# The sync engine's paced loading of the second modulation weights and the first two W_OUT slots: part order and gating

A Trainium2 kernel in raw Bass, reviewed for correctness before it was run.

## The reference

~~~python
import math
import jax, jax.numpy as jnp
from jax import lax
import numpy as np
D_MODEL = 1024
BATCH = 1
SEQ = 512
DEPTH = 1
CTX_LEN = 256
GRID_W = 64
D_MIX = D_MODEL
D_CONV = D_MIX // 2
D_RWKV = D_MIX - D_CONV
RWKV_HEAD = 64
RWKV_HEADS = D_RWKV // RWKV_HEAD
W_LORA = 64
A_LORA = 64
G_LORA = 128
N_DIR = 2
D_FF = ((8 * D_MODEL // 3 + 127) // 128) * 128
PROJ = 3 * D_CONV + 3 * D_RWKV + W_LORA + A_LORA + G_LORA
RMS_EPS = 1e-6
GN_EPS = 64e-5
DECAY_SCALE = math.exp(-0.5)
def rms_norm(x, g):
    xf = x.astype(jnp.float32)
    y = xf * lax.rsqrt(jnp.mean(xf * xf, axis=-1, keepdims=True) + RMS_EPS)
    return (y * g.astype(jnp.float32)).astype(x.dtype)
def modulate(h, shift, scale):
    return h * (1 + scale) + shift
def split_proj(p):
    sizes = (D_CONV, D_CONV, D_CONV, D_RWKV, D_RWKV, D_RWKV, W_LORA, A_LORA, G_LORA)
    idx = [int(i) for i in np.cumsum(sizes)[:-1]]
    return jnp.split(p, idx, axis=-1)
def shortconv1d(u, w):
    up = jnp.pad(u, ((0, 0), (1, 1), (0, 0)))
    return up[:, :-2] * w[0] + up[:, 1:-1] * w[1] + up[:, 2:] * w[2]
def dwconv_grid(u, w, b, rows, cols):
    bsz, t, ch = u.shape
    img = u.reshape(bsz, rows, cols, ch)
    out = lax.conv_general_dilated(img, w[:, :, None, :].astype(u.dtype), (1, 1), "SAME",
                                   dimension_numbers=("NHWC", "HWIO", "NHWC"),
                                   feature_group_count=ch)
    return out.reshape(bsz, t, ch) + b
def to_heads(t):
    return t.astype(jnp.float32).reshape(t.shape[0], t.shape[1], RWKV_HEADS, RWKV_HEAD)
def wkv_scan(state0, r, decay, kk, b, v, k, reverse):
    def step(S, inp):
        r_t, w_t, kk_t, b_t, v_t, k_t = inp
        sa = jnp.einsum("bhvk,bhk->bhv", S, kk_t)
        S = (S * w_t[:, :, None, :] - sa[..., None] * b_t[:, :, None, :]
             + v_t[..., None] * k_t[:, :, None, :])
        return S, jnp.einsum("bhvk,bhk->bhv", S, r_t)
    xs = tuple(jnp.swapaxes(t, 0, 1) for t in (r, decay, kk, b, v, k))
    S, ys = lax.scan(step, state0, xs, reverse=reverse)
    return S, jnp.swapaxes(ys, 0, 1)
def rwkv_scans(r, k, v, w_lo, a_lo, lp, init):
    kk = to_heads(k * lp["k_k"])
    kk = kk * lax.rsqrt(jnp.maximum(jnp.sum(kk * kk, axis=-1, keepdims=True), 1e-24))
    rh, vh = to_heads(r), to_heads(v)
    y_sum = None
    finals = []
    for d in range(N_DIR):
        decay = jnp.exp(-DECAY_SCALE * jax.nn.sigmoid(lp["w0"][d] + jnp.tanh(w_lo) @ lp["w_up"][d]))
        a = jax.nn.sigmoid(lp["a0"][d] + a_lo @ lp["a_up"][d])
        k_d = k * (1 + (a - 1) * lp["k_a"])
        state, y = wkv_scan(init[d], rh, to_heads(decay), kk, kk * to_heads(a), vh, to_heads(k_d),
                            reverse=(d == 1))
        y_sum = y if y_sum is None else y_sum + y
        finals.append(state)
    return y_sum, finals
def rwkv_output(y, r, k, v, g_lo, lp):
    bsz, t = y.shape[:2]
    mu = jnp.mean(y, axis=-1, keepdims=True)
    var = jnp.mean(jnp.square(y - mu), axis=-1, keepdims=True)
    yn = ((y - mu) * lax.rsqrt(var + GN_EPS)).reshape(bsz, t, D_RWKV) * lp["ln_g"] + lp["ln_b"]
    bonus = jnp.sum(to_heads(r) * to_heads(k) * lp["r_k"].astype(jnp.float32), axis=-1, keepdims=True) * to_heads(v)
    gate = jax.nn.sigmoid(g_lo) @ lp["g_up"]
    return ((yn + bonus.reshape(bsz, t, D_RWKV)) * gate).astype(r.dtype)
def mixer_block(h, lp, init, need_output):
    cb, cc, cx, r, k, v, w_lo, a_lo, g_lo = split_proj(h @ lp["w_in"])
    y, finals = rwkv_scans(r, k, v, w_lo, a_lo, lp, init)
    if not need_output:
        return None, finals
    y_conv = cb * shortconv1d(cc * cx, lp["conv_a_w"])
    y_rwkv = rwkv_output(y, r, k, v, g_lo, lp)
    return jnp.concatenate([y_conv, y_rwkv], axis=-1) @ lp["w_out"], finals
def conv_ffn(h, lp, rows, cols):
    gate, val = jnp.split(h @ lp["ffn_w_up"], 2, axis=-1)
    gate = dwconv_grid(gate, lp["ffn_conv_w"], lp["ffn_conv_b"], rows, cols)
    return (jax.nn.silu(gate) * val) @ lp["ffn_w_down"]
def first_inputs(seed: int = 0) -> dict:
    key = jax.random.key(seed)
    ks = jax.random.split(key, 32)
    L, D = DEPTH, D_MODEL
    def nrm(k, shape, s):
        return jax.random.normal(k, shape, jnp.float32) * s
    return {
        "x": nrm(ks[0], (BATCH, SEQ, D), 1.0),
        "c": nrm(ks[1], (BATCH, D), 1.0),
        "ctx": nrm(ks[2], (BATCH, CTX_LEN, D), 1.0),
        "c_ctx": nrm(ks[3], (D,), 1.0),
        "ada_w": nrm(ks[4], (L, D, 6 * D), 0.5 * D ** -0.5),
        "ada_b": nrm(ks[5], (L, 6 * D), 0.01),
        "norm1_g": 1.0 + nrm(ks[6], (L, D), 0.1),
        "norm2_g": 1.0 + nrm(ks[7], (L, D), 0.1),
        "w_in": nrm(ks[8], (L, D, PROJ), D ** -0.5),
        "conv_a_w": nrm(ks[9], (L, 3, D_CONV), 3 ** -0.5),
        "rw_w0": nrm(ks[10], (L, N_DIR, D_RWKV), 0.5),
        "rw_w_up": nrm(ks[11], (L, N_DIR, W_LORA, D_RWKV), 0.5 * W_LORA ** -0.5),
        "rw_a0": nrm(ks[12], (L, N_DIR, D_RWKV), 0.5),
        "rw_a_up": nrm(ks[13], (L, N_DIR, A_LORA, D_RWKV), 0.5 * A_LORA ** -0.5),
        "rw_k_k": 0.85 + nrm(ks[14], (L, D_RWKV), 0.05),
        "rw_k_a": 1.0 + nrm(ks[15], (L, D_RWKV), 0.05),
        "rw_r_k": nrm(ks[16], (L, RWKV_HEADS, RWKV_HEAD), 0.1),
        "rw_g_up": nrm(ks[17], (L, G_LORA, D_RWKV), G_LORA ** -0.5),
        "rw_ln_g": 1.0 + nrm(ks[18], (L, D_RWKV), 0.1),
        "rw_ln_b": nrm(ks[19], (L, D_RWKV), 0.01),
        "w_out": nrm(ks[20], (L, D_MIX, D), D_MIX ** -0.5),
        "ffn_w_up": nrm(ks[21], (L, D, 2 * D_FF), D ** -0.5),
        "ffn_conv_w": nrm(ks[22], (L, 3, 3, D_FF), 1.0 / 3.0),
        "ffn_conv_b": nrm(ks[23], (L, D_FF), 0.01),
        "ffn_w_down": nrm(ks[24], (L, D_FF, D), D_FF ** -0.5),
        "final_g": 1.0 + nrm(ks[25], (D,), 0.1),
    }
def first_block(x, c, ctx, c_ctx, ada_w, ada_b, norm1_g, norm2_g, w_in, conv_a_w,
              rw_w0, rw_w_up, rw_a0, rw_a_up, rw_k_k, rw_k_a, rw_r_k, rw_g_up, rw_ln_g, rw_ln_b,
              w_out, ffn_w_up, ffn_conv_w, ffn_conv_b, ffn_w_down, final_g):
    bsz = x.shape[0]
    rows = x.shape[1] // GRID_W
    zero_state = jnp.zeros((bsz, RWKV_HEADS, RWKV_HEAD, RWKV_HEAD), jnp.float32)
    for l in range(DEPTH):
        last = l == DEPTH - 1
        lp = {
            "w_in": w_in[l], "conv_a_w": conv_a_w[l], "w0": rw_w0[l], "w_up": rw_w_up[l],
            "a0": rw_a0[l], "a_up": rw_a_up[l], "k_k": rw_k_k[l], "k_a": rw_k_a[l],
            "r_k": rw_r_k[l], "g_up": rw_g_up[l], "ln_g": rw_ln_g[l], "ln_b": rw_ln_b[l],
            "w_out": w_out[l], "ffn_w_up": ffn_w_up[l], "ffn_conv_w": ffn_conv_w[l],
            "ffn_conv_b": ffn_conv_b[l], "ffn_w_down": ffn_w_down[l],
        }
        mod = jax.nn.silu(c) @ ada_w[l] + ada_b[l]
        sh1, sc1, g1, sh2, sc2, g2 = [m[:, None, :] for m in jnp.split(mod, 6, axis=-1)]
        csh1, csc1, cg1, csh2, csc2, cg2 = jnp.split(jax.nn.silu(c_ctx) @ ada_w[l] + ada_b[l], 6, axis=-1)
        hc = modulate(rms_norm(ctx, norm1_g[l]), csh1, csc1)
        out_c, ctx_states = mixer_block(hc, lp, (zero_state, zero_state), not last)
        hx = modulate(rms_norm(x, norm1_g[l]), sh1, sc1)
        out_x, _ = mixer_block(hx, lp, ctx_states, True)
        x = x + g1 * out_x
        hx = modulate(rms_norm(x, norm2_g[l]), sh2, sc2)
        x = x + g2 * conv_ffn(hx, lp, rows, GRID_W)
        if not last:
            ctx = ctx + cg1 * out_c
            hc = modulate(rms_norm(ctx, norm2_g[l]), csh2, csc2)
            ctx = ctx + cg2 * conv_ffn(hc, lp, 1, ctx.shape[1])
    return rms_norm(x, final_g)
MIX_WIDTH = D_MODEL
HG_HEADS = 4
HG_DK = 128
HG_DV = 128
HG_KEY_WIDTH = HG_HEADS * HG_DK
HG_VAL_WIDTH = HG_HEADS * HG_DV
HG_CHUNK = 64
ATT_HEADS = 8
ATT_KV_HEADS = 2
ATT_GROUP = ATT_HEADS // ATT_KV_HEADS
ATT_HD = 64
ATT_Q_WIDTH = ATT_HEADS * ATT_HD
ATT_KV_WIDTH = ATT_KV_HEADS * ATT_HD
WINDOW = 128
ATT_BLOCK = 128
HG_COLS = 2 * HG_KEY_WIDTH + 2 * HG_VAL_WIDTH
ATT_COLS = ATT_Q_WIDTH + 2 * ATT_KV_WIDTH
IN_COLS = HG_COLS + ATT_COLS
D_FF_2 = 2816
CONV_W = 3
EPS = 1e-6
def rmsnorm(x, w, eps=EPS):
    xf = x.astype(jnp.float32)
    inv = lax.rsqrt(jnp.mean(xf * xf, axis=-1, keepdims=True) + eps)
    return (xf * inv * w.astype(jnp.float32)).astype(x.dtype)
def hgrn2_chunkwise(q, k, v, log_f):
    B, S, H, DK = q.shape
    DV = v.shape[-1]
    n = S // HG_CHUNK
    def to_chunks(a):
        return a.astype(jnp.float32).reshape(B, n, HG_CHUNK, H, a.shape[-1]).transpose(1, 0, 3, 2, 4)
    qc, kc, vc, gc = to_chunks(q), to_chunks(k), to_chunks(v), to_chunks(log_f)
    causal = jnp.tril(jnp.ones((HG_CHUNK, HG_CHUNK), dtype=bool))[:, :, None]
    def step(state, inp):
        qi, ki, vi, gi = inp
        b = jnp.cumsum(gi, axis=2)
        rel = b[:, :, :, None, :] - b[:, :, None, :, :]
        decay = jnp.exp(jnp.where(causal, rel, -jnp.inf))
        scores = jnp.einsum('bhtk,bhsk,bhtsk->bhts', qi, ki, decay)
        intra = jnp.einsum('bhts,bhsv->bhtv', scores, vi)
        inter = jnp.einsum('bhtk,bhkv->bhtv', qi * jnp.exp(b), state)
        b_last = b[:, :, -1:, :]
        new_state = state * jnp.exp(b_last)[:, :, 0, :, None] + jnp.einsum(
            'bhsk,bhsv->bhkv', ki * jnp.exp(b_last - b), vi)
        return new_state, intra + inter
    state0 = jnp.zeros((B, H, DK, DV), jnp.float32)
    _, out = lax.scan(step, state0, (qc, kc, vc, gc))
    return out.transpose(1, 0, 3, 2, 4).reshape(B, S, H, DV)
def sliding_window_attention_with_sinks(q, k, v, sinks):
    B, S = q.shape[0], q.shape[1]
    nb = S // ATT_BLOCK
    scale = 1.0 / math.sqrt(ATT_HD)
    qb = q.astype(jnp.float32).reshape(B, nb, ATT_BLOCK, ATT_KV_HEADS, ATT_GROUP, ATT_HD)
    def band_keys(a):
        ap = jnp.pad(a.astype(jnp.float32), ((0, 0), (ATT_BLOCK, 0), (0, 0), (0, 0)))
        ap = ap.reshape(B, nb + 1, ATT_BLOCK, ATT_KV_HEADS, ATT_HD)
        return jnp.concatenate([ap[:, :-1], ap[:, 1:]], axis=2)
    kb, vb = band_keys(k), band_keys(v)
    scores = jnp.einsum('bnqhgd,bnkhd->bnhgqk', qb, kb) * scale
    qi = jnp.arange(ATT_BLOCK)[:, None]
    kj = jnp.arange(2 * ATT_BLOCK)[None, :]
    dist = qi + ATT_BLOCK - kj
    band = (dist >= 0) & (dist < WINDOW)
    key_pos = jnp.arange(nb)[:, None] * ATT_BLOCK + jnp.arange(2 * ATT_BLOCK)[None, :] - ATT_BLOCK
    mask = band[None] & (key_pos >= 0)[:, None, :]
    scores = jnp.where(mask[None, :, None, None], scores, -jnp.inf)
    sink = sinks.astype(jnp.float32).reshape(ATT_KV_HEADS, ATT_GROUP)[None, None, :, :, None, None]
    m = jnp.maximum(jnp.max(scores, axis=-1, keepdims=True), sink)
    p = jnp.exp(scores - m)
    denom = jnp.sum(p, axis=-1, keepdims=True) + jnp.exp(sink - m)
    out = jnp.einsum('bnhgqk,bnkhd->bnqhgd', p / denom, vb)
    return out.reshape(B, S, ATT_HEADS * ATT_HD)
def causal_depthwise_conv(a, w, b):
    C = a.shape[-1]
    y = lax.conv_general_dilated(
        a, w[:, None, :].astype(a.dtype), window_strides=(1,), padding=[(CONV_W - 1, 0)],
        dimension_numbers=('NWC', 'WIO', 'NWC'), feature_group_count=C)
    return y + b.astype(a.dtype)
def second_inputs(seed: int = 0) -> dict:
    key = jax.random.key(seed)
    ks = jax.random.split(key, 16)
    f32 = jnp.float32
    nrm = lambda k, shape, s: jax.random.normal(k, shape, f32) * s
    return {
        "x": jax.random.normal(ks[0], (BATCH, SEQ, D_MODEL), f32),
        "norm_mix_w": 1.0 + nrm(ks[1], (DEPTH, D_MODEL), 0.02),
        "w_in": nrm(ks[2], (DEPTH, D_MODEL, IN_COLS), D_MODEL ** -0.5),
        "b_attn": nrm(ks[3], (DEPTH, ATT_COLS), 0.02),
        "lb_logits": nrm(ks[4], (DEPTH + 1, HG_KEY_WIDTH), 0.1),
        "hg_norm_w": 1.0 + nrm(ks[5], (DEPTH, HG_DV), 0.02),
        "sinks": nrm(ks[6], (DEPTH, ATT_HEADS), 0.5),
        "w_out": nrm(ks[7], (DEPTH, MIX_WIDTH, D_MODEL), MIX_WIDTH ** -0.5),
        "norm_ffn_w": 1.0 + nrm(ks[8], (DEPTH, D_MODEL), 0.02),
        "w_gate": nrm(ks[9], (DEPTH, D_MODEL, D_FF_2), D_MODEL ** -0.5),
        "w_up": nrm(ks[10], (DEPTH, D_MODEL, D_FF_2), D_MODEL ** -0.5),
        "conv_w": nrm(ks[11], (DEPTH, CONV_W, D_FF_2), CONV_W ** -0.5),
        "conv_b": nrm(ks[12], (DEPTH, D_FF_2), 0.02),
        "w_down": nrm(ks[13], (DEPTH, D_FF_2, D_MODEL), D_FF_2 ** -0.5),
        "final_norm_w": 1.0 + nrm(ks[14], (D_MODEL,), 0.02),
    }
def second_block(x, norm_mix_w, w_in, b_attn, lb_logits, hg_norm_w, sinks, w_out,
              norm_ffn_w, w_gate, w_up, conv_w, conv_b, w_down, final_norm_w):
    B, S, _ = x.shape
    lb_all = jnp.cumsum(jax.nn.softmax(lb_logits.astype(jnp.float32), axis=0), axis=0)[:DEPTH]
    h = x
    for l in range(DEPTH):
        u = rmsnorm(h, norm_mix_w[l])
        proj = u @ w_in[l]
        hq, hf, hi, hg, att = jnp.split(
            proj, [HG_KEY_WIDTH, 2 * HG_KEY_WIDTH, 2 * HG_KEY_WIDTH + HG_VAL_WIDTH, HG_COLS], axis=-1)
        lb = lb_all[l]
        f = lb + (1.0 - lb) * jax.nn.sigmoid(hf.astype(jnp.float32))
        log_f = jnp.log(f).reshape(B, S, HG_HEADS, HG_DK)
        k_hg = (1.0 - f).reshape(B, S, HG_HEADS, HG_DK)
        q_hg = hq.astype(jnp.float32).reshape(B, S, HG_HEADS, HG_DK) * (HG_DK ** -0.5)
        v_hg = hi.reshape(B, S, HG_HEADS, HG_DV)
        o_hg = hgrn2_chunkwise(q_hg, k_hg, v_hg, log_f)
        o_hg = rmsnorm(o_hg, hg_norm_w[l]).reshape(B, S, HG_VAL_WIDTH)
        o_hg = (o_hg * jax.nn.silu(hg.astype(jnp.float32))).astype(h.dtype)
        att = att + b_attn[l]
        aq, ak, av = jnp.split(att, [ATT_Q_WIDTH, ATT_Q_WIDTH + ATT_KV_WIDTH], axis=-1)
        o_att = sliding_window_attention_with_sinks(
            aq.reshape(B, S, ATT_HEADS, ATT_HD),
            ak.reshape(B, S, ATT_KV_HEADS, ATT_HD),
            av.reshape(B, S, ATT_KV_HEADS, ATT_HD),
            sinks[l]).astype(h.dtype)
        mix = jnp.concatenate([o_hg, o_att], axis=-1)
        h = h + mix @ w_out[l]
        v = rmsnorm(h, norm_ffn_w[l])
        gate = causal_depthwise_conv(v @ w_gate[l], conv_w[l], conv_b[l])
        h = h + (jax.nn.silu(gate) * (v @ w_up[l])) @ w_down[l]
    return rmsnorm(h, final_norm_w)
def setup_inputs(seed=0):
    out = dict(first_inputs(seed))
    for name, value in second_inputs(seed + 1).items():
        if name != "x":
            out[name + "_2"] = value
    return out
def reference(
    x, c, ctx, c_ctx, ada_w, ada_b, norm1_g, norm2_g, w_in, conv_a_w, rw_w0, rw_w_up, rw_a0,
    rw_a_up, rw_k_k, rw_k_a, rw_r_k, rw_g_up, rw_ln_g, rw_ln_b, w_out, ffn_w_up, ffn_conv_w,
    ffn_conv_b, ffn_w_down, final_g, norm_mix_w_2, w_in_2, b_attn_2, lb_logits_2, hg_norm_w_2,
    sinks_2, w_out_2, norm_ffn_w_2, w_gate_2, w_up_2, conv_w_2, conv_b_2, w_down_2,
    final_norm_w_2,
):
    x = first_block(
        x, c, ctx, c_ctx, ada_w, ada_b, norm1_g, norm2_g, w_in, conv_a_w, rw_w0, rw_w_up, rw_a0,
        rw_a_up, rw_k_k, rw_k_a, rw_r_k, rw_g_up, rw_ln_g, rw_ln_b, w_out, ffn_w_up, ffn_conv_w,
        ffn_conv_b, ffn_w_down, final_g,
    )
    return second_block(
        x, norm_mix_w_2, w_in_2, b_attn_2, lb_logits_2, hg_norm_w_2, sinks_2, w_out_2,
        norm_ffn_w_2, w_gate_2, w_up_2, conv_w_2, conv_b_2, w_down_2, final_norm_w_2,
    )
_drawn_inputs = setup_inputs
def setup_inputs(seed=0):
    import zlib
    import numpy as np
    out = dict(_drawn_inputs(seed))
    spreads = {}
    factors = {'ctx': 3.706,
     'c_ctx': 8.0,
     'rw_w_up': 3.573,
     'rw_k_k': 8.0,
     'rw_k_a': 5.677,
     'rw_ln_g': 3.886,
     'rw_ln_b': 8.0,
     'ffn_conv_b': 8.0,
     'b_attn_2': 3.978,
     'hg_norm_w_2': 5.973,
     'sinks_2': 8.0,
     'norm_ffn_w_2': 3.902,
     'conv_b_2': 5.795,
     'final_norm_w_2': 2.865}
    for name, (base, spread) in spreads.items():
        noise = np.random.default_rng([zlib.crc32(name.encode()), seed]).standard_normal(out[name].shape)
        drawn = base * np.exp(spread * noise) if base else spread * noise
        out[name] = __import__('jax').numpy.asarray(drawn.astype(out[name].dtype))
    for name, factor in factors.items():
        out[name] = (out[name] * factor).astype(out[name].dtype)
    return out
~~~

## The kernel before

This version passed the check below.

Parts that the change does not touch are left out, as marked.

~~~python
from contextlib import ExitStack
import numpy as np
import concourse.bass as bass
from concourse import mybir
F32 = mybir.dt.float32
F32R = mybir.dt.float32r
U32 = mybir.dt.uint32
ALU = mybir.AluOpType
ACT = mybir.ActivationFunctionType
AX = mybir.AxisListType
P = 128
D = 1024
KB = D // P
TX = 512
TC = 256
TT = TC + TX
DFF = 2816
FB = DFF // P
HALF = FB // 2
GRID_W = 64
GRID_H = TX // GRID_W
DECAY = float(np.exp(-0.5))
EPS = 1e-6
GN_EPS = 64e-5
HD = 64
L = 64
NJ = 4
NCC, NCX = TC // L, TX // L
NC = NCC + NCX
LEVELS = 6
HC = 128
NH = 4
NB = TX // HC
NQ = 8
HLEV = 7
LOW = 32
NHB = NH * NB
VEC = {}
# ... lines 39 to 45 left out
NVEC = _n
CON = {}
# ... lines 48 to 52 left out
NCON = _n
AT_LEVEL = CON["maskw"][0]
NFIRST = CON["maskw"][0]
NLEVEL = 6 * LOW
def constants():
# ... lines 58 to 82 left out
    for name, a in (("maskw", maskw), ("masky1", masky1)):
        put(name, both(np.stack(a, 1)))
    put("masks", np.concatenate([np.stack([np.stack((kr, nr)[::1 - 2 * half], 1) for nr, kr in zip(masknr, maskkr)], 1)
                                 for half in range(2)]))
    reset = np.ones((NJ, L))
    reset[:, 0] = 0
# ... lines 89 to 92 left out
    c[:, NCON:] = np.tile(level.transpose(2, 0, 1).reshape(LOW, NLEVEL), (P // LOW, 1))
# ... lines 94 to 99 left out
RING = 2
STAGES = (("ADA1", 8, 1), ("W_IN", 8, 2), ("W_INB", 1, 3), ("W_INC", 4, 4), ("ADA2", 16, 1), ("W_OUT", 4, 2),
          ("UP1", FB, 2), ("DOWN1", 16, 1), ("W_IN2", 11, 2), ("W_OUT2", 4, 2), ("UP2", FB, 2), ("DOWN2", 16, 1))
SLOT, DONE = {}, []
_n = _g = 0
for _name, _slots, _per in STAGES:
    SLOT[_name] = _g
    for _ in range(_slots):
        _n += _per
        DONE.append(_n)
    _g += _slots
PARTS = 4
PACED = range(SLOT["ADA2"] + 2, SLOT["W_OUT"] + 2)
LANDED, _count = [], [0, 0]
for _g in range(_g):
    if _g >= SLOT["W_IN"]:
        _count[_g % 2] += PARTS if _g in PACED else 1
    LANDED.append(_count[_g % 2])
WHOLE = ("ADA1", "ADA2")
PIECE, FREED = {}, []
_n = 0
for _name, _slots, _per in STAGES:
    PIECE[_name] = _n
    for _ in range(_slots):
# ... lines 124 to 126 left out
        else:
            FREED.append(("product", DONE[len(FREED)]))
def in_pairs(eng, n, body, peel=False):
    first = 0
# ... lines 131 to 139 left out
def two_blocks(nc, xT, ctxT, vec, con, band, w8, w11, lora, gup, outT):
    with ExitStack() as ctx:
        def sb(name, shape, dt=F32):
            return ctx.enter_context(nc.sbuf_tensor(name, shape, dt))
        s = {}
        def sem(*names):
            for name in names:
                s[name] = ctx.enter_context(nc.semaphore(name))
        banks = [ctx.enter_context(nc.psum_tensor(f"bank{b}", [P, 512], F32)) for b in range(8)]
        x = sb("x", [P, KB, TX])
        v = sb("v", [P, NVEC])
        k_ = sb("k_", [P, NCON])
        ring = sb("ring", [P, RING, 2 * KB * P])
        mod = sb("mod", [P, 6 * KB, 2])
        gains = sb("gains", [P, 3, KB])
# ... lines 155 to 158 left out
        NARENA = 41792
        def overlay(name, at, dt, *shape):
            assert at + int(np.prod(shape)) <= NARENA
            with nc.sbuf_tensor(f"{name}_from", [P, at], F32) if at else ExitStack():
                with nc.sbuf_tensor(name, [P, *shape], dt) as a:
# ... lines 164 to 254 left out
        NSUM = 5
# ... lines 256 to 267 left out
        AS, AV = Area(at_scan), Area(4 * TT)
        class Scan:
# ... lines 270 to 274 left out
            def rest(self, d):
                A = AS if d else AV
# ... lines 277 to 303 left out
        yst_wide, yc, ysq, y_free, y_free2, y_free3, y_rwkv = (A3.take(4, TX) for _ in range(7))
        yst_wide = yst_wide.rearrange("p b (j t) -> p b j t", j=NJ)
        yst = rstd_c[:, 8:8 + 8 * NJ].rearrange("p (b j h) -> p b j h", b=4, j=NJ)
        gate_gain = rT
        y_means = [banks[b] for b in (0, 3, 4, 7)]
        gate_banks = [banks[b] for b in (1, 5, 2, 6)]
        assert (staged, A3.at) == (at_n, at_s + 7 * 4 * TX)
        A4 = Area(0, ffn_sb)
        pad = [A4.take(GRID_H + 2, GRID_W + 2) for _ in range(2)]
        pad1 = [a.rearrange("p y x -> p (y x)")[:, 0:TX + 2] for a in pad]
        conv = [A4.take(TX) for _ in range(2)]
        silu = [A4.take(TX) for _ in range(2)]
        tap_w = [A4.take(10) for _ in range(2)]
        h_2 = Area(at_h).take(KB, TX)
        A5 = Area(0)
        qh, kh, vv, g2, aq = (A5.take(4, TX) for _ in range(5))
        ak, av = A5.take(TX), A5.take(TX)
        S_2, S_3 = A5.take(NH, HC), A5.take(NH, HC)
        assert A5.at == at_z
        Z = [A5.take(NHB * HC) for _ in range(2)]
        cum = A5.take(4, TX)
        sT, qe = A5.take(4, TX), A5.take(4, TX)
        assert A5.at == at_h
        S_in = [None, Area(at_w + 2 * KB * P).take(NH, HC), S_2, S_3]
        A6 = Area(at_mix)
        v_tok2, k_tok2 = A6.take(4, TX), A6.take(4, TX)
        diag = A6.take(NHB * LOW)
        band_sb = A6.take(2 * HC)
        vat = A6.take(NB, HC)
        lbv, oml = A6.take(4), A6.take(4)
        e_last, st2 = A6.take(NH, NB), A6.take(NHB)
        small = [[A6.take(4) for _ in range(5)] for _ in range(4)]
        hreset = diag
        og, sqg = vv, Area(at_z + NHB * HC).take(4, TX)
        pp = [Area(1024 * u).take(2, 2, 2 * HC) for u in range(4)]
        pT = [Area(at_z + 2 * NHB * HC + 1024 * u).take(2, 2, 2, HC) for u in range(2)]
        MIXED = (4, 5, 0, 1, 2, 3, 6, 7)
        MIX_HIGH = 5 * KB
        root_banks = [banks[b] for b in (3, 2, 0, 3)]
        def flat2(a):
            return a.rearrange("p h t -> p (h t)")
        def blocks16(a, t=HC):
            return a.rearrange("p (b t) -> p b t", t=t)
        def keys_of(i):
            return slice(0 if i else HC, 2 * HC)
        sem("x_in", "ctx_in", "vec_in", "con_in", "lora_in", *(f"ada_in{g}" for g in range(KB)), "slot_in0", "slot_in1")
        sem("product", "taken")
        sem("silu_c", "ada_row", "ada_turned", "mod", "squares", "square_sum", "mean_sq", "root", "root_mm", "sq_acc", "normed")
        sem("w_hi", "w_lo", "pair_half", "w_part", "h_f", "h_hi", "act_hi", "act_lo")
        sem("silu_pad", "head_sq", "head_sum", "head_rec", "head_root", "low_tanh", "conv_ready", "presets", "val_out",
            "z_mm", "gate", "pre_mm", "pre_out")
        sem("y_mean", "y_centred", "y_root_mm", "g_sig", "gate_mm", "gate_gain", "gate_bonus", "mixed")
        per_scan = ("cum", "pe", "einv", "kt", "rt", "bh", "kd", "kh", "nk_mm", "nk", "tok_mm", "tok", "Sp",
                    "gu_mm", "gu", "ds_mm", "S", "y_mm", "y_out", "nx_mm", "w", "dx_mm", "X", "Y1", "Y")
        for d in range(2):
            sem(*(f"{n}{d}" for n in per_scan))
        sem("pad_S")
        sem("pads_clean", "gate_in", "first_tap", "conv", "silu", "val_free")
        sem("masks_in", "lb", "forget", "cum_f", "cum_scan", "keys_hg", "g_silu", "pads2")
        sem("h_d", "h_e", "h_z", "h_mm", "h_s", "h_t", "h_ec", "h_qe", "h_v_mm", "h_v", "h_k_mm", "h_k", "h_ds", "h_S",
            "h_o_mm", "h_o", "h_r_mm", "h_n")
        sem("a_s_mm", "a_ds", "a_p", "a_es", "a_pn", "a_v_mm", "a_v", "a_t_mm", "a_t", "a_o_mm", "a_o")
        sem("mix2", "out")
        sem("dve_step", "act_step", "pool_step")
        class Steps:
            def __init__(self, eng, name):
                self.eng, self.sem, self.n, self.per, self.i = eng, s[name], 0, 0, 0
            def do(self, ins):
                ins.then_inc(self.sem, 1)
                self.n += 1
            def last(self, but=0):
                self.eng.wait_ge(self.sem, self.n - but + self.per * self.i)
            def loop(self, i, per):
                self.i, self.per, self.at = i, per, self.n
            def end(self, turns):
                assert self.n - self.at == self.per, (self.n - self.at, self.per)
                self.n = self.at + self.per * turns
                self.per = self.i = 0
        def slot_view(g, blocks=2 * KB):
            return ring[:, g % 2, 0:blocks * P].rearrange("p (k m) -> p k m", m=P)
        def slot_ready(eng, g, i):
            eng.wait_ge(s[f"slot_in{g % 2}"], 16 * LANDED[g] + 16 * i)
        PARTED = {"W_OUT": 0, "UP1": 1, "W_IN2": 2, "W_OUT2": 3}
        HALF_K = (slice(0, KB // 2), slice(KB // 2, KB))
        def place(d, n):
            if n < NCC:
                return n * L if d == 0 else TC - L - n * L
            return TC + (n - NCC) * L if d == 0 else TT - L - (n - NCC) * L
        def side(a, l, e):
            return a.rearrange("p (b e s) -> p b e s", e=2, s=1 << l - 1)[:, :, e, :]
        def sides(a, l, e):
            return a.rearrange("p j (b e s) -> p (j b) e s", e=2, s=1 << l - 1)[:, :, e, :]
        HALVES = (slice(0, HD), slice(HD, P))
        def head(r):
            return r.start // HD
        def across(r):
            return HALVES[1 - head(r)]
        def values(d, n):
            c = place(d, n) // L
            return v_c[:, c] if c < NCC else v_x[:, c - NCC]
        def keys_at(d, q):
            if q < NCC or q % 2:
                return scans[d].bk
            return kT[:, :, 2 * L * d:2 * L * d + 2 * L].rearrange("p j (e t) -> p j e t", e=2)
        def scores_at(d, q):
            if q < NCC:
                return scans[d].nk[:, q % 2]
            return scans[d].nk[:, (q + 2) % 3] if (q + 2) % 3 < 2 else nk_third[d]
        def keys_made(d, q):
            return gates[:, d, 0, place(d, q - 1) // L] if q else scans[0].tok[:, 2 * d:2 * d + 2].rearrange("p j e t -> p (j e) t")
        def value_bank(c):
            return banks[(6, 7, 2, 3)[(c + 1) % 4]]
        def met(n):
            return NCC - 1 - n if n < NCC else 2 * NCC + NCX - 1 - n
        bank = [banks[0:4], banks[4:8]]
        def four(b, at, w, of=None):
            return b[:, at:at + NJ * (of or w)].rearrange("p (j t) -> p j t", j=NJ)[:, :, 0:w]
        st, table_at = rstd_c[:, 0:8], rstd_c[:, 8:9]
        sums_a = [banks[4 + b][:, 0:1] for b in range(4)]
        sums_x = [banks[b][:, 0:1] for b in range(4)]
        sums_b = [banks[2][:, 0:1], banks[3][:, 0:1], banks[0][:, 0:1], banks[2][:, 1:2]]
        rr = rstd[:, :]
        FIRST = SLOT["W_IN"]
        TAKEN_IN = 35
        block = ctx.enter_context(nc.Block())
        @block.sync
        def _(sp):
            def load(g, i, src, at, used):
                if used is not None:
                    sp.wait_ge(s[used[0]], used[1])
                if src is w8:
                    to = ring[:, g % 2, :].rearrange("p (c n) -> p c n", c=2)
                    ap = w8[bass.ds(2 * at + 4 * i, 2)].rearrange("c p n -> p c n")
                else:
                    to = ring[:, g % 2, 0:HALF * P]
                    ap = w11[bass.ds(at + 2 * i, 1)].rearrange("c p n -> p (c n)")
                sp.dma_start(to, ap).then_inc(s[f"slot_in{g % 2}"], 16)
            def load_stage(name, src, at, begun=0):
                g = SLOT[name]
                _, n, per = next(st for st in STAGES if st[0] == name)
                for u in range(begun, min(2, n)):
                    load(g + u, 0, src, at + u, FREED[g + u - 2] if g > FIRST else None)
                if n > 3:
                    with sp.Fori(1, n // 2) as i:
                        for u in range(2):
                            by, n0 = FREED[g + u]
                            step = FREED[g + u + 2][1] - n0
                            load(g + u, i, src, at + u, (by, n0 - step + step * i))
                if n > 2 and n % 2:
                    load(g, n // 2, src, at, FREED[g + n - 3])
            def pace(m, u, e):
                if m < NCC - 2:
                    return m, 2 * (3 + 2 * u) + e
                return (m, 2 * 5 + e) if u == 0 else (m + 1, 2 * 2 + e)
            def load_paced(g, at, m, u):
                sp.wait_ge(s["product"], DONE[g - 2])
                to = ring[:, g % 2, :].rearrange("p (c n) -> p c n", c=2)
                for e in range(PARTS):
                    step, l = pace(m, u, e)
                    sp.wait_ge(s[("nx_mm0", "dx_mm0")[l % 2]], 5 * step + l // 2 - 1)
                    c, half = e // 2, slice(KB * P // 2 * (e % 2), KB * P // 2 * (e % 2 + 1))
                    sp.dma_start(to[:, c, half], w8[2 * at + c][:, half]).then_inc(s[f"slot_in{g % 2}"], 16)
            sp.dma_start(v[:, :], vec).then_inc(s["vec_in"], 16)
            def load_ada(first, last):
                for g in range(first, last):
                    sp.dma_start(ada_w[g].rearrange("p e k m -> p e (k m)"),
                                 w8[0:2 * KB].rearrange("(e k) p n -> p e k n", e=2)[:, :, g]).then_inc(s[f"ada_in{g}"], 16)
            sp.dma_start(k_[:, 0:NFIRST], con[:, 0:NFIRST]).then_inc(s["con_in"], 16)
            sp.dma_start(x[:, :, :], xT).then_inc(s["x_in"], 16)
            load_ada(0, 1)
            load(FIRST, 0, w8, 8, None)
            load_ada(1, KB)
            sp.dma_start(ctx_sb, ctxT).then_inc(s["ctx_in"], 16)
            load_stage("W_IN", w8, 8, 1)
            sp.dma_start(k_[:, NFIRST:NCON], con[:, NFIRST:NCON]).then_inc(s["masks_in"], 16)
            sp.wait_ge(s["product"], DONE[SLOT["W_IN"] - 1])
            for k, r in enumerate(HALVES):
                for d in range(2):
                    sp.dma_start(up[d][r].rearrange("p j t -> p (j t)"),
                                 lora[r].rearrange("p (d k n) -> p d k n", d=2, k=2)[:, d, k]).then_inc(s["lora_in"], 16)
            load_stage("W_INB", w8, 16)
            load_stage("W_INC", w8, 17)
            g = SLOT["ADA2"]
            for u in range(2):
                load(g + u, 0, w8, 21 + u, FREED[g + u - 2])
            for m in range(8):
                for u in range(2):
                    g = PACED[2 * m + u]
                    load_paced(g, 21 + g - SLOT["ADA2"], m, u)
            sp.wait_ge(s["bh0"], 2 * NCC)
            sp.dma_start(gup_sb, gup).then_inc(s["lora_in"], 16)
            load_stage("W_OUT", w8, 37, 2)
            load_stage("UP1", w8, 41)
            load_stage("DOWN1", w11, 0)
            for n, slot in enumerate((2, 3, 0, 1, 4, 5, 10, 8, 9, 6, 7)):
                g = SLOT["W_IN2"] + n
                load(g, 0, w8, 63 + slot, FREED[g - 2])
                if n == 3:
                    sp.dma_start(band_sb, band[:, 1, :]).then_inc(s["masks_in"], 16)
                    sp.dma_start(k_[:, AT_LEVEL:AT_LEVEL + NLEVEL], con[:, NCON:]).then_inc(s["masks_in"], 16)
            load_stage("W_OUT2", w8, 74)
            load_stage("UP2", w8, 78)
            load_stage("DOWN2", w11, 16)
            for k in range(0, KB, 2):
                sp.wait_ge(s["normed"], 8 * KB + k)
                sp.dma_start(outT[:, k:k + 2], x[:, k:k + 2, :]).then_inc(s["out"], 16)
            sp.wait_ge(s["out"], 16 * KB // 2)
        @block.tensor
        def _(pe):
            mm = nc.tensor.matmul
            def narrow(out, w, moving, **flags):
                for c in range(0, P, 32):
                    last = mm(out[c:c + 32], w[:, c:c + 32], moving, tile_position=(0, c), **flags)
                return last
            def ada_rows(w, out):
                for k in range(2):
                    for q in range(4):
                        last = mm(out[32 * q:32 * q + 32, :].rearrange("r (c m) -> r c m", c=2), siluc[:, 2 * q + k, :],
                                  w[:, :, 2 * q + k, :], start=k == 0, stop=k == 1, tile_position=(0, 32 * q))
                last.then_inc(s["product"], 1)
            def ada_sums(g):
                pe.wait_ge(s["ada_row"], g + 1)
                for e in range(2):
                    at = 2 * P * (g % 2) + P * e
                    last = narrow(banks[4 + g % 4][:, 2 * P + 2 * e:2 * P + 2 * e + 2], ada_row[:, g // 2, at:at + P], quarters,
                                  start=True, stop=True)
                last.then_inc(s["ada_turned"], 1)
            def sum_squares(sq, sums, count, first=0):
                for k in range(first, KB):
                    pe.wait_ge(s["squares"], count + k + 1)
                    last = blocks_summed(sums, sq[:, k, :], k == first, k == KB - 1 and not first)
                return last
            def blocks_summed(sums, src, first, last):
                for b, to in enumerate(sums):
                    ins = narrow(to, src[:, P * b:P * b + P], ones[:, 0:1], start=first, stop=last)
                return ins
            def sum_rest(acc, count):
                pe.wait_ge(s["sq_acc"], 1 + count)
                blocks_summed(sums_a, acc, True, False)
            def sum_last(sq, count):
                pe.wait_ge(s["squares"], count)
                blocks_summed(sums_a, sq, False, True).then_inc(s["square_sum"], 1)
            def root_spread(bank, at, blocks=4):
                for b in range(blocks):
                    last = nc.tensor.transpose(bank[:, P * b:P * b + P], st[:, at + b:at + b + 1].broadcast_to([P, P]), ident)
                last.then_inc(s["root_mm"], 1)
            def of_block(a, k):
                return a[k // 4][:, k % 4, :] if isinstance(a, list) else a[:, k, :]
            def split_product(out, w, n, hi, lo, k0, first, last, when=None, second=None):
                for k in range(n):
                    if when is not None:
                        pe.wait_ge(s[when[0]], when[1] + k + 1)
                    if second is not None and k == KB // 2:
                        pe.wait_ge(s["w_lo"], second)
                    for m, (a, b) in enumerate(((0, lo), (1, hi), (0, hi))):
                        ins = mm(out, w[:, a, k, :], of_block(b, k0 + k),
                                 start=first and k == 0 and m == 0, stop=last and k == n - 1 and m == 2)
                ins.then_inc(s["product"], 1)
            def paired_block(outs, ws, hi, lo, normed, k, parted=True):
                pe.wait_ge(s["normed"], normed + k + 1)
                for c, (out, w) in enumerate(zip(outs, ws)):
                    for m, (a, b) in enumerate(((0, lo), (1, hi), (0, hi))):
                        ins = mm(out, w[:, a, k, :], of_block(b, k), start=k == 0 and m == 0,
                                 stop=k == KB - 1 and m == 2)
                    if k == KB - 1:
                        ins.then_inc(s["product"], 1)
                    elif parted and c == 0 and k == KB // 2 - 1:
                        ins.then_inc(s["pair_half"], 1)
            def paired_product(outs, ws, hi, lo, normed):
                for k in range(KB):
                    paired_block(outs, ws, hi, lo, normed, k)
            def part_ready(name, n):
                pe.wait_ge(s["w_part"], 2 * PARTED[name] + 2)
                return n
            def stage(name, prods, taken, normed=None, before_last=None, base=0, begun=False, between=None, freed=None):
                n0 = PIECE[name]
                n = next(st[1] for st in STAGES if st[0] == name)
                q = len(prods)
                def body(i, u):
                    start = isinstance(i, int) and i == 0
                    if start and u == 0 and begun:
                        return
                    if start and u == 0 and normed is not None:
                        pe.wait_ge(s["w_lo"], n0 + 2)
                        if taken > 1:
                            pe.wait_ge(s["taken"], taken)
                        paired_product([banks[c][:, 0:t] for c, (_, _, t) in enumerate(prods)], w_of[name],
                                       *prods[0][1], normed)
                        return
                    for c, (blk, (hi, lo), t) in enumerate(prods):
                        second = None
                        if start and (u, c) == (1, 0) and name in PARTED:
                            second = part_ready(name, n0 + 3)
                        else:
                            pe.wait_ge(s["w_lo"], 4 * i + n0 + 2 * u + blk + 1)
                        if not start:
                            pe.wait_ge(s["taken"], 2 * q * i + taken + q * u + c + 1 - 2 * q)
                        elif freed and u == 0:
                            pe.wait_ge(s["taken"], min(freed + c, taken))
                        if between and start and (u, c) == (1, 1):
                            between()
                        if before_last and (i, u, c) == (1, 1, 3):
                            pe.wait_ge(s["head_rec"], 1)
                        split_product(banks[(base + q * u + c) % (2 * q)][:, 0:t], w_of[name][blk], KB, hi, lo, 0, True, True,
                                      second=second)
                if n == 1:
                    body(0, 0)
                elif before_last:
                    body(0, 0)
                    body(0, 1)
                    body(1, 0)
                    before_last()
                    body(1, 1)
                else:
                    in_pairs(pe, n, body, peel=True)
            def head_sums():
                pe.wait_ge(s["head_sq"], NJ)
                pe.wait_ge(s["taken"], 27)
                for j in range(NJ):
                    for b in range(TT // P):
                        last = narrow(banks[7][:, 8 * b + 2 * j:8 * b + 2 * j + 2], kk_sq[:, j, P * b:P * b + P], headpair,
                                      start=True, stop=True)
                last.then_inc(s["head_sum"], 1)
            def ffn_up(name, used, normed, beside=()):
                n0 = PIECE[name]
                def body(i, u):
                    if isinstance(i, int) and i == 0 and u == 0 and not beside:
                        pe.wait_ge(s["w_lo"], n0 + 2)
                        paired_product([banks[c][:, :] for c in range(2)], w_up, hf_hi, hf_lo, normed)
                        return
                    for c in range(2):
                        second = None
                        if isinstance(i, int) and (i, u, c) == (0, 1, 0) and name in PARTED:
                            second = part_ready(name, n0 + 3)
                        else:
                            pe.wait_ge(s["w_lo"], 4 * i + n0 + 2 * u + c + 1)
                        if not (isinstance(i, int) and i == 0):
                            pe.wait_ge(s[("gate_in", "val_free")[c]], 2 * i + used + u - 1)
                        first = isinstance(i, int) and i == 0 and u == 0 and c == 0
# ... lines 643 to 647 left out
            def ffn_down(name, taken, used):
                n0 = PIECE[name]
                def tile(i, m):
# ... lines 651 to 653 left out
                    else:
                        pe.wait_ge(s["taken"], taken + 2 * i + m - 1)
                    for half in range(2):
                        pe.wait_ge(s["w_lo"], 4 * i + n0 + 2 * m + half + 1)
                        split_product(banks[m][:, :], w_down[half], HALF, act_hi, act_lo, HALF * half,
                                      half == 0, half == 1, ("act_lo", used + HALF * half) if start else None)
                tile(0, 0)
                tile(0, 1)
# ... lines 662 to 900 left out
            def ada_part(n, u):
# ... lines 902 to 904 left out
                done("y_out", 0, n - NCC + 1)
                g = SLOT["ADA2"] + 2 * (n + 1) + u
                slot_ready(pe, g, 0)
                ada_rows(slot_view(g).rearrange("p (c k) m -> p c k m", c=2), banks[0][:, 2 * P * u:2 * P * u + 2 * P])
# ... lines 909 to 1262 left out
            def out2_begun(first, last):
                for n in range(first, last):
# ... lines 1265 to 1271 left out
                    for c in range(2):
# ... lines 1273 to 1275 left out
                        if n == KB - 1:
                            ins.then_inc(s["product"], 1)
                        elif c == 0 and n == 5:
                            ins.then_inc(s["pair_half"], 1)
# ... lines 1280 to 1363 left out
        def _(se):
# ... lines 1365 to 1375 left out
            def root(r):
                roots[0] += 1
                se.wait_ge(s["mean_sq"], roots[0])
                act_f(r, r, ACT.Sqrt).then_inc(s["root"], 1)
            def high(w, g, blocks, at, used, i, step):
                slot_ready(se, g, i)
                se.wait_ge(s["product"], used + step * i)
                act_f(w[:, 0], slot_view(g)[:, at:at + blocks, :], ACT.Copy).then_inc(s["w_hi"], 1)
            def split_up(name, i, u, c):
                p0 = DONE[SLOT[name] - 1]
                used = p0 if isinstance(i, int) and i == 0 and u == 0 else p0 + 2 * u - 2 + c + 1
                high(w_of[name][c], SLOT[name] + u, KB, c * KB, used, i, 4)
# ... lines 1388 to 1392 left out
            def rest_high(name):
                g = SLOT[name] + 1
                se.wait_ge(s["product"], DONE[SLOT[name] - 1] + 1)
                act_f(w_of[name][0][:, 0, HALF_K[1]], slot_view(g)[:, HALF_K[1], :], ACT.Copy).then_inc(s["w_hi"], 1)
            def split_down(name, i, m, half):
                p0 = DONE[SLOT[name] - 1]
                start = isinstance(i, int) and i == 0 and m == 0
                g = SLOT[name] + 2 * m + half
                slot_ready(se, g, 2 * i)
                if not (start and half == 0):
                    se.wait_ge(s["product"], p0 if start else p0 + 2 * m + half - 1 + 4 * i)
                act_f(w_down[half][:, 0], slot_view(g, HALF), ACT.Copy).then_inc(s["w_hi"], 1)
            def split_first(name):
                for c in range(2):
                    split_up(name, 0, 0, c)
            split_n = [0]
            def squares_split(name, taken, to, gain=None, then=None):
                part_high(name)
                for j in range(4):
                    for c in range(2):
# ... lines 1413 to 1417 left out
                        elif then:
                            high(w_up[c], SLOT[then], KB, c * KB, DONE[SLOT[name] - 1], 0, 0)
                        se.wait_ge(s["taken"], taken + m + 1)
                        if gain is not None:
# ... lines 1422 to 1439 left out
            def modulation_row(g):
                se.wait_ge(s["product"], g + 1)
                at = 2 * P * (g % 2)
                act_f(ada_row[:, g // 2, at:at + 2 * P], banks[4 + g % 4][:, 0:2 * P],
# ... lines 1444 to 1458 left out
            split_n[0] += 2 * KB
            def take(to, bank, product, **kw):
                se.wait_ge(s["product"], product)
                act_f(to, bank, ACT.Copy, **kw).then_inc(s["taken"], 1)
            p_in = DONE[SLOT["W_IN"] - 1]
            def next_high(name, i, u, c, used, step):
                g = SLOT[name] + u + 1
                high(w_of[name][c], g, KB, c * KB, used, i, step)
            def take_x(i, u, after=None):
                for c in range(2):
# ... lines 1469 to 1600 left out
            def ada_row_out(n):
                if n >= 7:
                    return
                se.wait_ge(s["product"], DONE[SLOT["ADA2"] + 2 * (n + 1) + 1])
                act_f(ada_row2.rearrange("p m t -> p (m t)"), banks[0][:, :], ACT.Copy).then_inc(s["ada_row"], 1)
            n, m, q = -1, 0, 1
# ... lines 1607 to 1691 left out
            def ffn(first, up, down, taken, name):
                p0 = DONE[SLOT[up] - 1]
                def act_high(j):
                    se.wait_ge(s["val_free"], first + j + 1)
# ... lines 1696 to 1703 left out
                def gate_in(i, u):
                    f0 = VEC["fcw"][0] + 10 * (2 * i + u)
                    act_f(tap_w[u], v[:, bass.ds(f0, 10)], ACT.Copy).then_inc(s["first_tap"], 1)
                    se.wait_ge(s["product"], p0 + 4 * i + 2 * u + 1)
                    act_f(pad[u][:, 1:1 + GRID_H, 1:1 + GRID_W],
                          banks[2 * u][:, :].rearrange("p (y x) -> p y x", y=GRID_H),
# ... lines 1710 to 1770 left out
            act_f(lbv, lbv, ACT.Sigmoid).then_inc(s["forget"], 1)
            p_in2 = DONE[SLOT["W_IN2"] - 1]
            def taken2(t):
                if t == 0:
# ... lines 1775 to 1777 left out
                bank, bias = banks[t % 2][:, :], vcol("batt")
                se.wait_ge(s["product"], p_in2 + t + 1)
                if t < 4:
                    ins = act_f(cum[:, t, :], bank, ACT.Sigmoid)
# ... lines 1782 to 1943 left out
        def _(pool):
# ... lines 1945 to 1950 left out
            pool.wait_ge(s["masks_in"], 16)
            pool.wait_ge(s["product"], DONE[SLOT["ADA2"] - 1])
            for d, sc in enumerate(scans):
                nc.gpsimd.memset(sc.S, 0.0).then_inc(s["presets"], 1)
# ... lines 1955 to 2082 left out
        def _(dve):
            V = nc.vector
# ... lines 2085 to 2144 left out
            def rest_low(name):
                w, slot, at = w_of[name][0], slot_view(SLOT[name] + 1), HALF_K[1]
                dve.wait_ge(s["w_hi"], PIECE[name] + 3)
                V.tensor_tensor(w[:, 1, at], slot[:, at, :], w[:, 0, at], ALU.subtract).then_inc(s["w_lo"], 1)
            def low_down(name, i, m, half):
                dve.wait_ge(s["w_hi"], 4 * i + PIECE[name] + 2 * m + half + 1)
                w = w_down[half]
                V.tensor_tensor(w[:, 1], slot_view(SLOT[name] + half, HALF), w[:, 0],
                                ALU.subtract).then_inc(s["w_lo"], 1)
            dve.wait_ge(s["vec_in"], 16)
# ... lines 2155 to 2537 left out
            def residual_tile(p0, p, m, bank, gate):
                dve.wait_ge(s["product"], p0 + p)
                xm = x[:, m, :] if isinstance(m, int) else x[:, bass.ds(m, 1), :].rearrange("p a t -> p (a t)")
                if gate is None:
# ... lines 2542 to 2545 left out
            def residual(name, gate=None, low=None, then=None, base=0):
                p0 = DONE[SLOT[name] - 1]
                def low_part(m):
                    split_n[0] += 1
# ... lines 2550 to 2577 left out
            def ffn(first, up, down, taps, per, gate=None, scale=None):
                p0 = DONE[SLOT[up] - 1]
                def body(i, u, last=False):
                    start = isinstance(i, int) and i == 0
# ... lines 2582 to 2592 left out
                    if scale is not None:
                        dve.wait_ge(s["product"], p0 + 4 * i + 2 * u + 1)
                        V.tensor_tensor(pad1[u][:, 2:2 + TX], banks[2 * u][:, :], scale, ALU.mult).then_inc(s["gate_in"], 1)
                    if first == 0:
# ... lines 2597 to 2608 left out
                    if scale is not None:
                        steps.do(V.tensor_tensor(silu[u], silu[u], scale, ALU.mult))
                        steps.last()
                    dve.wait_ge(s["product"], p0 + 4 * i + 2 * u + 2)
                    V.tensor_tensor(silu[u], silu[u], banks[2 * u + 1][:, :], ALU.mult).then_inc(s["val_free"], 1)
                body(0, 0)
# ... lines 2615 to 2622 left out
                body(FB // 2 - 1, 1, last=True)
                p1 = DONE[SLOT[down] - 1]
                def tile(i, m, last=False):
                    if not last:
# ... lines 2627 to 2871 left out
def _arrange(a):
# ... lines 2873 to 2885 left out
    ada = _tiles(g["ada_w"][0])
    w8 = np.concatenate([ada[:16], _tiles(w_in), ada[16:], _tiles(g["w_out"][0]), _tiles(up1),
                         _tiles(w_in2), _tiles(w_out2), _tiles(up2)])
    w11 = np.concatenate([_halves(g["ffn_w_down"][0]), _halves(g["w_down_2"][0])])
# ... lines 2890 to 2923 left out
    return {
        "xT": features(g["x"][0]), "ctxT": features(g["ctx"][0]), "vec": vec, "con": constants(),
        "band": band_masks(), "w8": w8, "w11": w11,
        "lora": lora.reshape(P, 16 * P), "gup": np.ascontiguousarray(g["rw_g_up"][0]),
    }
def kernel(**inputs):
# ... lines 2930 to 2933 left out
    args = {n: nc.dram_tensor(n, a.shape, mybir.dt.from_np(a.dtype), kind="ExternalInput").ap()
            for n, a in arrays.items()}
    out = nc.dram_tensor("outT", (P, KB, TX), F32, kind="ExternalOutput").ap()
# ... lines 2937 to 2941 left out
~~~

## The change

The sixteen ring slots in `PACED` were loaded in quarters, each quarter held back until a given level of the scan. The new `load_paced(m)` drops the tie to scan steps and lets the transfers pace themselves. It issues the quarters of a slot pair alternately, and each quarter after the first waits until the previous quarter of its own slot has landed. The first quarter still waits for the product that frees the slot, so weights should arrive earlier while at most one part per slot is in flight.

~~~diff
--- before.py
+++ after.py
@@ -450,20 +450,20 @@
                             step = FREED[g + u + 2][1] - n0
                             load(g + u, i, src, at + u, (by, n0 - step + step * i))
                 if n > 2 and n % 2:
                     load(g, n // 2, src, at, FREED[g + n - 3])
-            def pace(m, u, e):
-                if m < NCC - 2:
-                    return m, 2 * (3 + 2 * u) + e
-                return (m, 2 * 5 + e) if u == 0 else (m + 1, 2 * 2 + e)
-            def load_paced(g, at, m, u):
-                sp.wait_ge(s["product"], DONE[g - 2])
-                to = ring[:, g % 2, :].rearrange("p (c n) -> p c n", c=2)
+            def load_paced(m):
                 for e in range(PARTS):
-                    step, l = pace(m, u, e)
-                    sp.wait_ge(s[("nx_mm0", "dx_mm0")[l % 2]], 5 * step + l // 2 - 1)
                     c, half = e // 2, slice(KB * P // 2 * (e % 2), KB * P // 2 * (e % 2 + 1))
-                    sp.dma_start(to[:, c, half], w8[2 * at + c][:, half]).then_inc(s[f"slot_in{g % 2}"], 16)
+                    for u in range(2):
+                        g = PACED[2 * m + u]
+                        at = 21 + g - SLOT["ADA2"]
+                        to = ring[:, g % 2, :].rearrange("p (c n) -> p c n", c=2)
+                        if e == 0:
+                            sp.wait_ge(s["product"], DONE[g - 2])
+                        else:
+                            sp.wait_ge(s[f"slot_in{g % 2}"], 16 * (LANDED[g] - PARTS + e))
+                        sp.dma_start(to[:, c, half], w8[2 * at + c][:, half]).then_inc(s[f"slot_in{g % 2}"], 16)
             sp.dma_start(v[:, :], vec).then_inc(s["vec_in"], 16)
             def load_ada(first, last):
                 for g in range(first, last):
                     sp.dma_start(ada_w[g].rearrange("p e k m -> p e (k m)"),
@@ -486,11 +486,9 @@
             g = SLOT["ADA2"]
             for u in range(2):
                 load(g + u, 0, w8, 21 + u, FREED[g + u - 2])
             for m in range(8):
-                for u in range(2):
-                    g = PACED[2 * m + u]
-                    load_paced(g, 21 + g - SLOT["ADA2"], m, u)
+                load_paced(m)
             sp.wait_ge(s["bh0"], 2 * NCC)
             sp.dma_start(gup_sb, gup).then_inc(s["lora_in"], 16)
             load_stage("W_OUT", w8, 37, 2)
             load_stage("UP1", w8, 41)
~~~

## The check

The check is the build for the chip, then a run in the instruction-level simulator with its race detector on. The run must end, and the outputs must be finite and agree with the reference within bounds. The ways it can end:

A. it passes
B. a data race: two accesses to the same memory (SBUF, PSUM or DRAM) that nothing orders, a PSUM bank conflict among them
C. a semaphore race: a wait that different increments can meet, or an increment or clear that is not ordered with a wait and can change what the wait sees
D. deadlock or hang: instructions wait on each other for ever, whether the build finds the cycle, the simulator stops, or the run times out
E. NaN or inf turns up in an output or on the way
F. wrong values: finite, but they differ from the reference by more than the check allows
G. a read of memory that was never written or still holds another tile's data, or an access out of bounds
H. the build refuses the kernel: no space, an operand or instruction that the hardware rules do not allow, or a check of the builder such as low-precision accumulation
I. the chip stops the program with an error

## The review, before the run

**Indices.** The stage table gives `SLOT["ADA2"]` = 21 and `SLOT["W_OUT"]` = 37. `PACED` is therefore 23..38, sixteen slots, exactly covered by `PACED[2 * m + u]` for m 0..7 and u 0..1. `at = 21 + g - SLOT["ADA2"]` runs 23..38. Its last two values, 37 and 38, are the W_OUT tiles, and `load_stage("W_OUT", w8, 37, 2)` continues after them. The destination `to[:, c, half]` and source `w8[2 * at + c][:, half]` are unchanged. The four parts are disjoint and fill the slot.

**Ring slot reuse.** The DMA writes a slot and, for ADA2, PE reads it in `ada_rows`, whose last matmul increments `product`. The first part waits `s["product"], DONE[g - 2]`, and g-2 is always an ADA2 slot (21..36). Parts 1 to 3 follow part 0 in sync program order, so they inherit that guard. PE cannot read early, because `slot_ready(pe, g, 0)` asks for all four parts.

**Counts on `slot_in0` and `slot_in1`.** `LANDED[g]` already includes `PARTS` for a paced slot, so `LANDED[g] - PARTS + e` equals the earlier DMAs on that semaphore plus e.
- When the wait for part e is reached, exactly that many DMAs have been issued on it, so the wait requires all of them.
- The two slots of a pair have opposite parity, so interleaving never mixes their counts.
- The Trainium skill, "DMA: Bandwidth & Descriptors", warns that two DMAs sharing a semaphore can satisfy a partial count. Here a partial count is waited on only when nothing later is in flight.
- At e = 0 no slot wait is needed. `DONE[g-2]` follows PE's own full wait on slot g-2.
- Totals are unchanged, so later `slot_ready` values hold, including the `16 * i` loop forms.

**Deadlock.** Interleaving adds one dependency: parts 1..3 of g now sit behind the wait on `DONE[g-1]` for slot g+1's first part.
- For m = 0, slot 23 needs product 22, whose slot is loaded beforehand by the plain `load`.
- For m > 0, slot g-1 was fully issued in the previous call. PE consumes it before g, since `DONE` is a running count and `ada_part` takes slots in order.
- For m = 7, W_OUT slot 37 needs product 36. Its reader's `high` on ACT already waits for `DONE[SLOT["W_OUT"] - 1]`, the same count.
- No ADA2 slot is read by another engine, so no cycle closes.

**Edges removed.** Sync no longer waits on `nx_mm0` or `dx_mm0`.
- For ring traffic those edges only led from PE through a DMA back to PE, which is in order anyway.
- After the paced loads, sync issues the `gup_sb` load. Previously it came within scan step 8: m = 7, u = 1 waited for counts 41 and 42. Now it follows product `DONE[36]` and `s["bh0"], 2 * NCC`.
- Product 36 comes after PE's `done("y_out", 0, n - NCC + 1)` with n = 6, a count of 3 from x steps 4, 5 and 6. That is well beyond the four context steps that `bh0` names. Only memory overlaid by `gup_sb` and still used around step 7 could be exposed, and the explicit `bh0` wait indicates the area is dead by then.
- The first ACT split of W_OUT keeps its `product` wait, and ACT itself runs in order through the scan.

**PSUM.** `ada_rows` may reach bank 0 sooner, but its `y_out` guard and ACT's `product` wait before reading bank 0 are untouched.

**Shapes, numerics, build.** The DMAs carry the same bytes and shapes, with no new engine operands. The `nx_mm0` and `dx_mm0` increments simply have fewer waiters. Values cannot change if order holds.

**Least trust.** The `gup_sb` load deserves the least trust: its overlay is not shown and its indirect ordering became weaker. Next is the added `DONE[g-1]` dependency, which the slot order closes.

Chances: A 91%, B 4%, C 1.5%, D 2%, E 0.2%, F 0.5%, G 0.4%, H 0.3%, I 0.1%.

Forecast: A

## The result

The version passed the check. It also gave the right result on a Trainium2 chip.

## An earlier try

An earlier version of this change failed with a semaphore race:

~~~text
SemaphoreRace: SP (I-127) waits for semaphore $114 slot_in1 >= 128, which can be met by SP (I-122) (incremented it to 128) and also by SP (I-124) (incremented it to 144): on hardware the wait may pass after either.
~~~

From that version to this one:

~~~diff
--- before.py
+++ after.py
@@ -445,34 +445,30 @@
                     load(g + u, 0, src, at + u, FREED[g + u - 2] if g > FIRST else None)
                 if n > 3:
                     with sp.Fori(1, n // 2) as i:
                         for u in range(2):
                             by, n0 = FREED[g + u]
                             step = FREED[g + u + 2][1] - n0
                             load(g + u, i, src, at + u, (by, n0 - step + step * i))
                 if n > 2 and n % 2:
                     load(g, n // 2, src, at, FREED[g + n - 3])
-            def pace(m, u, e):
-                if m < NCC - 2:
-                    return m, 2 * (3 + 2 * u) + e
-                return (m, 2 * 5 + e) if u == 0 else (m + 1, 2 * 2 + e)
-            def load_paced(g, at, m, u):
-                sp.wait_ge(s["product"], DONE[g - 2])
-                to = ring[:, g % 2, :].rearrange("p (c n) -> p c n", c=2)
+            def load_paced(m):
                 for e in range(PARTS):
-                    step, l = pace(m, u, e)
-                    sp.wait_ge(s[("nx_mm0", "dx_mm0")[l % 2]], 5 * step + l // 2 - 1)
-                    if e > 1:
-                        sp.wait_ge(s[f"slot_in{g % 2}"], 16 * (LANDED[g] - PARTS + e - 1))
-                    elif g > PACED[0]:
-                        sp.wait_ge(s[f"slot_in{(g - 1) % 2}"], 16 * (LANDED[g - 1] - 1 + e))
                     c, half = e // 2, slice(KB * P // 2 * (e % 2), KB * P // 2 * (e % 2 + 1))
-                    sp.dma_start(to[:, c, half], w8[2 * at + c][:, half]).then_inc(s[f"slot_in{g % 2}"], 16)
+                    for u in range(2):
+                        g = PACED[2 * m + u]
+                        at = 21 + g - SLOT["ADA2"]
+                        to = ring[:, g % 2, :].rearrange("p (c n) -> p c n", c=2)
+                        if e == 0:
+                            sp.wait_ge(s["product"], DONE[g - 2])
+                        else:
+                            sp.wait_ge(s[f"slot_in{g % 2}"], 16 * (LANDED[g] - PARTS + e))
+                        sp.dma_start(to[:, c, half], w8[2 * at + c][:, half]).then_inc(s[f"slot_in{g % 2}"], 16)
             sp.dma_start(v[:, :], vec).then_inc(s["vec_in"], 16)
             def load_ada(first, last):
                 for g in range(first, last):
                     sp.dma_start(ada_w[g].rearrange("p e k m -> p e (k m)"),
                                  w8[0:2 * KB].rearrange("(e k) p n -> p e k n", e=2)[:, :, g]).then_inc(s[f"ada_in{g}"], 16)
             sp.dma_start(k_[:, 0:NFIRST], con[:, 0:NFIRST]).then_inc(s["con_in"], 16)
             sp.dma_start(x[:, :, :], xT).then_inc(s["x_in"], 16)
             load_ada(0, 1)
             load(FIRST, 0, w8, 8, None)
@@ -485,21 +481,19 @@
                 for d in range(2):
                     sp.dma_start(up[d][r].rearrange("p j t -> p (j t)"),
                                  lora[r].rearrange("p (d k n) -> p d k n", d=2, k=2)[:, d, k]).then_inc(s["lora_in"], 16)
             load_stage("W_INB", w8, 16)
             load_stage("W_INC", w8, 17)
             g = SLOT["ADA2"]
             for u in range(2):
                 load(g + u, 0, w8, 21 + u, FREED[g + u - 2])
             for m in range(8):
-                for u in range(2):
-                    g = PACED[2 * m + u]
-                    load_paced(g, 21 + g - SLOT["ADA2"], m, u)
+                load_paced(m)
             sp.wait_ge(s["bh0"], 2 * NCC)
             sp.dma_start(gup_sb, gup).then_inc(s["lora_in"], 16)
             load_stage("W_OUT", w8, 37, 2)
             load_stage("UP1", w8, 41)
             load_stage("DOWN1", w11, 0)
             for n, slot in enumerate((2, 3, 0, 1, 4, 5, 10, 8, 9, 6, 7)):
                 g = SLOT["W_IN2"] + n
                 load(g, 0, w8, 63 + slot, FREED[g - 2])
                 if n == 3:
~~~

## Why

**Partial waits on `slot_in0` and `slot_in1`.** This is the place an earlier try decides. That try waited for `16 * (LANDED[g] - PARTS + e - 1)` when `e > 1`, so two parts of a slot could be in flight.

For slot 23, the first in `PACED`, `LANDED` is 11, and seven transfers on `slot_in1` come before it, a count of 112. Its part 0 takes the count to 128 and its part 1 to 144. The wait before part 2 asked for 16 * (11 - 4 + 2 - 1) = 128 with both parts issued. Those are the numbers in the tool's message: 128 can be met by either increment.

The new line is `sp.wait_ge(s[f"slot_in{g % 2}"], 16 * (LANDED[g] - PARTS + e))`. Before part 1 it asks for 128 with only part 0 issued, before part 2 for 144, before part 3 for 160. Each value is the total of everything issued on that semaphore, so nothing later can help to meet it. Slot 24 does the same on `slot_in0`, from a base of 8: 144, 160, 176. The small slip that breaks it is the `- 1`.

**Interleaving.** Between two parts of slot g, sync issues a part of slot g+1. It has the other parity, hence the other semaphore, so the "all issued" argument survives. If both slots of a pair shared one semaphore, a wait that left out the sibling's part in flight could be met by either increment (not run).

**Start of a slot.** Part 0 needs no count on the slot semaphore, because `sp.wait_ge(s["product"], DONE[g - 2])` stands in. The product of slot g-2 comes after PE's `slot_ready(pe, g, 0)` for that slot, which asks for its whole total. The same wait keeps the DMA from overwriting weights PE is still reading. Parts 1 to 3 follow it in sync's program order.

**Final count.** `LANDED` is unchanged, so readers still ask for all four parts. The base version issued all four without slot waits and passed; in the lines shown, only the total is awaited there.

**Progress.** Parts 1 to 3 of slot g now stand behind part 0 of slot g+1, which waits for `DONE[g - 1]` in terms of g. For slot 23 that is `DONE[22]` = 45, and slot 22 comes from the plain `load` before the loop. For later pairs slot g-1 was fully issued by the previous `load_paced(m)`. Had slot g+1 waited for the product of slot g, three parts of slot g would lie after that wait in code order, and PE needs all four to make that product: a hang (not run).

**Dropped scan waits.** The earlier try still had the `nx_mm0` and `dx_mm0` waits, so its failure says nothing about dropping them. The passing run does: with the race detector on, neither the earlier writes into the ring nor the `gup_sb` load after the loop raced with anything. That load keeps `sp.wait_ge(s["bh0"], 2 * NCC)`, and it also follows slot 38's wait for `DONE[36]` = 59.

**Not settled.** The memory under `gup_sb` is in lines left out, so the run, not the text, shows that its old contents are dead. The earlier try's message names one race. Its cross-slot wait before slot 24, for 160 with 176 issued, looks ambiguous by the same count but is not in that message. No timing is shown, so nothing says whether the weights arrive sooner.

## On a chip

The Trainium skill's page "DMA: Bandwidth & Descriptors" says a DMA's semaphore counts up to 16 engines that finish independently, so on a chip a partial count with two DMAs in flight can pass before the first has landed; a simulator pass alone does not show those timings. Here the slot waits in `load_paced` ask for the total of what has been issued, and the chip run gave the right result. How fast the parts arrive on a chip rests on nothing shown.

## The review in hindsight

The forecast of A was right. The deciding step was "When the wait for part e is reached, exactly that many DMAs have been issued on it, so the wait requires all of them." It is the property the earlier try lacked by one part, and the review tied it to parity for the interleaved sibling.

The deadlock step was also sound: it found that parts 1 to 3 now stand behind the next slot's product wait and traced both ends, m = 0 and m = 7.

One statement was too broad: "For ring traffic those edges only led from PE through a DMA back to PE." That fits the ADA2 slots, but the paced range also holds slots 37 and 38 of W_OUT, which `high` on ACT and the low split on DVE read. The later line on ACT's `product` wait covers part of this. The conclusion was not affected.

`gup_sb` was fairly named as least trusted, since its overlay is in lines left out.

## What to carry to other kernels

When one semaphore counts several DMAs issued without waiting for one another, compare each partial wait with the number issued at that moment: it must ask for all of them, counting any that can be issued before it passes, and it is ambiguous when even one more of them can be in flight. A one-part lookahead on a shared semaphore was enough here for the check to refuse the kernel, even though the wait served to pace. If the loads need overlap and are waited for one by one, give each one in flight its own semaphore, or alternate between two as here, with one load in flight on each; loads of which only the total is awaited can share one. When loads are interleaved, also check that no load's wait needs a product that depends on parts issued later in the same queue.
